# A change to a kernel

A Trainium2 kernel in Tile for eight cores. Each change is traced through the code before it is run; then its result is given, and at the end why.

## The inputs

From the reference program:

~~~python
D_MODEL = 1024
BATCH = 1
SEQ = 256
DEPTH = 2
GRID_W = 64
CTX_LEN = 256
N_FOURIER_GROUPS = 4
FOURIER_GROUP = 128
FOURIER_WIDTH = N_FOURIER_GROUPS * FOURIER_GROUP
N_Q_HEADS = 8
N_KV_HEADS = 2
HEAD_DIM = 64
GROUP = N_Q_HEADS // N_KV_HEADS
ATTN_WIDTH = N_Q_HEADS * HEAD_DIM
KV_WIDTH = N_KV_HEADS * HEAD_DIM
WINDOW = 128
BLOCK = 128
ROPE_BASE = 10000.0
OFF_Q = FOURIER_WIDTH
OFF_K = OFF_Q + ATTN_WIDTH
OFF_V = OFF_K + KV_WIDTH
OFF_G = OFF_V + KV_WIDTH
IN_WIDTH = OFF_G + 2 * D_MODEL
D_FF_DENSE = 2816
N_EXPERTS = 8
TOP_K = 2
D_FF_EXPERT = 3584
N_DENSE = (DEPTH + 1) // 2
N_MOE = DEPTH // 2
N_MOD = 6
EPS = 1e-6
NEG = -1e30
kernel_name = "hybrid_fourier_swa_moe_dit"
_drawn_inputs = setup_float32
def setup_float32(seed: int = 0) -> dict:
    key = jax.random.key(0)
    ks = jax.random.split(key, 21)
    f32 = jnp.float32
    nrm = lambda k, shp, s: jax.random.normal(k, shp, f32) * s
    D = D_MODEL
    return {
        "x": nrm(ks[0], (BATCH, SEQ, D), 1.0),
        "c": nrm(ks[1], (BATCH, D), 1.0),
        "ctx": nrm(ks[2], (BATCH, CTX_LEN, D), 1.0),
        "c_ctx": nrm(ks[3], (D,), 1.0),
        "w_mod": nrm(ks[4], (DEPTH, D, N_MOD * D), 0.5 * D ** -0.5),
        "b_mod": nrm(ks[5], (DEPTH, N_MOD * D), 0.02),
        "norm1_g": 1.0 + nrm(ks[6], (DEPTH, D), 0.02),
        "norm2_g": 1.0 + nrm(ks[7], (DEPTH, D), 0.02),
        "w_in": nrm(ks[8], (DEPTH, D, IN_WIDTH), D ** -0.5),
        "sink": nrm(ks[9], (DEPTH, N_Q_HEADS), 0.5),
        "w_fourier": nrm(ks[10], (DEPTH, FOURIER_WIDTH, D), FOURIER_WIDTH ** -0.5),
        "w_attn": nrm(ks[11], (DEPTH, ATTN_WIDTH, D), ATTN_WIDTH ** -0.5),
        "w_out": nrm(ks[12], (DEPTH, D, D), D ** -0.5),
        "w_gate_d": nrm(ks[13], (N_DENSE, D, D_FF_DENSE), D ** -0.5),
        "w_up_d": nrm(ks[14], (N_DENSE, D, D_FF_DENSE), D ** -0.5),
        "w_down_d": nrm(ks[15], (N_DENSE, D_FF_DENSE, D), D_FF_DENSE ** -0.5),
        "w_router": nrm(ks[16], (N_MOE, D, N_EXPERTS), D ** -0.5),
        "w_gate_e": nrm(ks[17], (N_MOE, N_EXPERTS, D, D_FF_EXPERT), D ** -0.5),
        "w_up_e": nrm(ks[18], (N_MOE, N_EXPERTS, D, D_FF_EXPERT), D ** -0.5),
        "w_down_e": nrm(ks[19], (N_MOE, N_EXPERTS, D_FF_EXPERT, D), D_FF_EXPERT ** -0.5),
        "final_g": 1.0 + nrm(ks[20], (D,), 0.02),
    }
def setup_float32(seed=0):
    import zlib
    import numpy as np
    out = dict(_drawn_inputs(seed))
    spreads = {}
    factors = {'ctx': 2.942, 'norm1_g': 5.73, 'norm2_g': 4.626, 'sink': 8.0, 'final_g': 2.944}
    for name, (base, spread) in spreads.items():
        noise = np.random.default_rng([zlib.crc32(name.encode()), seed]).standard_normal(out[name].shape)
        drawn = base * np.exp(spread * noise) if base else spread * noise
        out[name] = __import__('jax').numpy.asarray(drawn.astype(out[name].dtype))
    for name, factor in factors.items():
        out[name] = (out[name] * factor).astype(out[name].dtype)
    return out
def setup_inputs():
    return {k: jnp.asarray(v).astype(jnp.bfloat16) for k, v in setup_float32(0).items()}
~~~

## The kernel

This version passes the check below. Parts that the changes do not touch are left out, as marked.

~~~python
from contextlib import ExitStack
import math
import ml_dtypes
import numpy as np
import concourse.bass as bass
from concourse import mybir
ALL = ("core_a", "core_b", "hbm")
BF = mybir.dt.bfloat16
F16 = mybir.dt.float16
F32 = mybir.dt.float32
I32 = mybir.dt.int32
ACTF = mybir.ActivationFunctionType
ALU = mybir.AluOpType
AX = mybir.AxisListType
GROUPS = [list(range(8))]
CAP = 96
NEG = -1e30
EPS = 1e-6
# ... lines 19 to 37 left out
def _split16(a):
    hi = a.astype(np.float16)
    lo = (a - hi.astype(np.float64)).astype(np.float16)
    return hi, lo
def _constants():
# ... lines 43 to 50 left out
    m0 = np.where(kk <= qq, 0.0, NEG).astype(np.float32)
    m1 = np.where(kk >= qq, 0.0, NEG).astype(np.float32)
# ... lines 53 to 64 left out
    sc = np.sin(angc) / math.sqrt(128.0)
# ... lines 66 to 72 left out
    cols = (t % 64).astype(np.float32)
# ... lines 74 to 85 left out
def kernel(tc, ins, outs):
# ... lines 87 to 98 left out
    def allgather(dst, src, pattern="R p f -> S p R f"):
        with tc.collective(replica_groups=GROUPS, shared_outs=[dst], sems=1, stream=next_stream()) as cc:
            (recv,) = cc.sems
            inc = cc.remote_dma_broadcast_einops(dst, src, remote_sem=recv, repeat=pattern)
            cc.wait_inc(recv, inc, acquire=[dst])
    def alltoall(dst, src, pattern="R p S f -> S p R f"):
        with tc.collective(replica_groups=GROUPS, shared_outs=[dst], sems=1, stream=next_stream()) as cc:
            (recv,) = cc.sems
            inc = cc.remote_dma_broadcast_einops(dst, src, remote_sem=recv, rearrange=pattern)
            cc.wait_inc(recv, inc, acquire=[dst])
    def reducescatter(dst, src, pattern="R p S f -> S p f"):
        with tc.collective(
            replica_groups=GROUPS, shared_outs=[dst], shared_ins=[src], sems=1, stream=next_stream()
        ) as cc:
            (recv,) = cc.sems
            inc = cc.remote_dma_broadcast_einops(dst, src, remote_sem=recv, reduce=pattern, op=ALU.add)
            cc.wait_inc(recv, inc, acquire=[dst], acquire_for_writing=[src])
    mm = nc.tensor.matmul
    act = nc.scalar.activation
    v = nc.vector
    with ExitStack() as es:
        cp = es.enter_context(tc.sbuf_pool(name="cp", bufs=1))
        e1 = es.enter_context(tc.sbuf_pool(name="e1", bufs=1))
        psum = es.enter_context(tc.psum_pool(name="ps", bufs=1))
        def ps(name, shape, dt=F32, tag="a", bufs=4):
            return psum.tile(shape, dt, name=name, tag=tag, bufs=bufs)
# ... lines 125 to 130 left out
        def load(dst, src, after=None):
            d = nc.sync.dma_start(out=dst, in_=src)
            if after is not None:
                gate(d, after)
            return d
# ... lines 136 to 143 stand in the diff
            return cp.tile([128, n, 256], dt, name=name, tag="t16_%d" % n, bufs=3)
        cvec = cp.tile([128, 2], BF, name="cvec")
        load(cvec[:, 0:1], ins["c"][0, :].rearrange("(p o) -> p o", o=1))
        load(cvec[:, 1:2], ins["c_ctx"][:].rearrange("(p o) -> p o", o=1))
        def load_wm(l, i, after=None):
# ... lines 149 to 158 stand in the diff
            rowsB[0:12, :], ins["b_mod"][:, :].rearrange("l (j d) -> (l j) d", j=6)[:, bass.ds(pid * 128, 128)]
        )
        load(rowsB[12:14, :], ins["norm1_g"][:, bass.ds(pid * 128, 128)])
# ... lines 162 to 170 left out
        identf = tab[:, 512:640]
        rotf = tab[:, 768:896]
        def win_seg(l, w, lo, n, start, after=None):
# ... lines 174 to 176 left out
        def load_win_qkv(l, w, after=None):
            win_seg(l, w, 192, 64, 1024 + (pid // 4) * 64, after)
            win_seg(l, w, 256, 64, 1152 + (pid // 4) * 64, after)
            win_seg(l, w, 128, 64, 512 + pid * 64, after)
        def load_win_ug(l, w, after=None):
            win_seg(l, w, 0, 128, (pid // 2) * 128, after)
# ... lines 183 to 189 stand in the diff
        wgd = pa_pool.tile([128, 8, 352], BF, name="wgd")
        wud = pa_pool.tile([128, 8, 352], BF, name="wud")
        wdd = pa_pool.tile([128, 3, 1024], BF, name="wdd")
        win1 = cp.tile([128, 8, 576], BF, name="win1")
        wfa1 = cp.tile([128, 8, 128], BF, name="wfa1")
        wo1 = cp.tile([128, 8, 128], BF, name="wo1")
        win = [win0, win1]
# ... lines 197 to 204 left out
        epools = {"E": e1}
        def expert_load(n, after=None):
            for _ in range(n):
# ... lines 208 to 223 stand in the diff
                etiles.append(view)
        ev = {}
        sv = cp.tile([128, 4], F16, name="sv")
# ... lines 227 to 229 left out
        v.tensor_scalar(out=tmp2[:], in0=tmp2[:], scalar1=0.5, scalar2=None, op0=ALU.mult)
        v.tensor_copy(sv[:, 0:2], tmp2[:])
        v.tensor_tensor(out=sv[:, 2:4], in0=tmp2[:], in1=sv[:, 0:2], op=ALU.subtract)
# ... lines 233 to 239 stand in the diff
        mhalf = cp.tile([128, 4], F32, name="mhalf")
        nc.gpsimd.memset(mhalf[:], -0.5)
        onesf = cp.tile([128, 128], F32, name="onesf")
        nc.gpsimd.memset(onesf[:], 1.0)
        def own_mods(l, w, j0, nj):
            pmm = ps("pmB", [128, 8, nj, 4])
            for j in range(nj):
                for k in range(8):
                    col = ((j0 + j) % 2) * 1024 + k * 128
# ... lines 249 to 283 left out
        for s in (1, 0):
            tp = ps("tpo", [128, 256], BF, tag="t", bufs=2)
            for t in range(2):
                nc.tensor.transpose(tp[:, t * 128 : (t + 1) * 128], xo[:, 2 * s + t, :], ident)
            xT[s] = pa_pool.tile([128, 256], F32, name="xT%d" % s)
            v.tensor_copy(xT[s][:], tp[:])
        def rstd_rows(name, sm):
            nc.gpsimd.tensor_tensor(out=sm, in0=sm, in1=mhalf[:, 0:2], op=ALU.pow)
            dg = cp.tile([128, 2, 128], F32, name="dg" + name, tag="dg", bufs=2)
            v.tensor_tensor(
                out=dg[:], in0=identf.unsqueeze(1).to_broadcast([128, 2, 128]),
                in1=sm.unsqueeze(2).to_broadcast([128, 2, 128]), op=ALU.mult,
            )
# ... lines 297 to 315 stand in the diff
        def modulated(name, x, rs, gs, sh):
            t = t32("nt" + name)
            v.scalar_tensor_tensor(out=t[:], in0=x[:], scalar=gs, in1=rs[:], op0=ALU.mult, op1=ALU.mult)
            h = t16("h" + name, 2)
            act(h[:, 0, :], t[:], ACTF.Identity, bias=sh)
            ev["h" + name] = v.scalar_tensor_tensor(
                out=h[:, 1, :], in0=t[:], scalar=sh, in1=h[:, 0, :], op0=ALU.add, op1=ALU.subtract
# ... lines 323 to 331 stand in the diff
                for i in range(passes):
                    m_ = mm(
                        pt, w[:, k, lo : lo + n], h[:, k, i, :], start=(k == 0 and i == 0),
                        stop=(k == 7 and i == passes - 1),
# ... lines 336 to 342 stand in the diff
                    for i in range(passes):
                        mm(
                            pv[:, t, :], h[:, k, i, t * 128 : (t + 1) * 128], w[:, k, 256:320],
# ... lines 346 to 351 stand in the diff
            kt = cp.tile([128, 256], F16, name="kt" + name, tag="kt", bufs=3)
            kl = cp.tile([64, 256], F16, name="kl" + name, tag="kl", bufs=3)
            act(kt[0:64, :], src, ACTF.Copy)
            v.tensor_tensor(out=kl[:], in0=src, in1=kt[0:64, :], op=ALU.subtract)
            v.tensor_copy(kt[64:128, :], kt[0:64, :])
            return kt, kl
        def q_split(name, src):
            qt = cp.tile([128, 256], F16, name="qt" + name, tag="qt", bufs=2)
# ... lines 360 to 365 stand in the diff
                proj(p[:], w, 128, 128, h)
                kr = t32("kr%d" % l)
# ... lines 368 to 379 stand in the diff
            t2 = t32("rt2_%d" % l)
            v.tensor_tensor(out=t1[:], in0=p[:], in1=tab[:, 0:256], op=ALU.mult)
            v.tensor_tensor(out=t2[:], in0=psw[:], in1=tab[:, 256:512], op=ALU.mult)
            kr = t32("krl%d" % l)
            v.tensor_tensor(out=t1[0:64, :], in0=t1[0:64, :], in1=t2[0:64, :], op=ALU.add)
            v.tensor_tensor(out=kr[0:64, :], in0=t1[64:128, :], in1=t2[64:128, :], op=ALU.add)
            return q_split("l%d" % l, t1[0:64, :]), k_split("l%d" % l, kr[0:64, :])
        def fo_write(fo, which, src, prec):
            if prec == 2:
# ... lines 389 to 399 stand in the diff
                mm(pab[:, t, :], u[:, 0, sl], cs[:, 0:128], start=True, stop=(prec == 1))
                if prec == 2:
# ... lines 402 to 408 stand in the diff
            seq = []
            for t in range(2):
                for i, base in ((0, 0), (1, 2)):
                    a = slice(64 * i, 64 * i + 64)
                    seq.append((ab[:, 0, t, a], dft[base][t]))
                    if prec == 2:
                        seq.append((ab[:, 0, t, a], dft[base + 1][t]))
                        seq.append((ab[:, 1, t, a], dft[base][t]))
            for n, (a, b) in enumerate(seq):
                mm(pf[:], a, b, start=(n == 0), stop=(n == len(seq) - 1))
            return fo_write(fo, 0, pf[:], prec)
        def scores(name, l, qt, keys, masks):
            nk = 2 * len(keys)
            res = []
            for qi in range(2):
                sp = ps("sp", [128, nk * 128])
                sl = slice(qi * 128, (qi + 1) * 128)
                for i, ((kt, kl), _) in reversed(list(enumerate(keys))):
                    m = masks and i == 0
                    dst = sp[:, i * 256 : (i + 1) * 256]
# ... lines 429 to 447 left out
        def values(name, phs, keys, fo, prec):
            nk = 2 * len(keys)
            po = ps("po", [64, 256])
            for qi in range(2):
# ... lines 452 to 457 left out
                for i in range(nk):
                    for j in range(prec):
                        mm(
                            po[:, sl], keys[i // 2][1][:, j, i % 2, :], ptt[:, i * 128 : (i + 1) * 128],
# ... lines 462 to 467 stand in the diff
                p = ps("pg", [128, 256])
                proj(p[:], w, lo, 128, h, passes)
                g = cp.tile([128, 256], F32, name="g%d%s" % (i, name), tag="gt", bufs=4)
                act(g[:], p[:], ACTF.Tanh, scale=0.5)
                ts.append(g)
            return ts
        def gated(name, tg, pf, pa_):
            y1 = t32("y1" + name)
            y2 = t32("y2" + name)
# ... lines 477 to 484 stand in the diff
                mm(pf[:], wf0[:, r, :], foe[:, r, 0, :], start=(r == 0), stop=(r == 7))
            for r in range(8):
                mm(pa_[:], wa0[:, r, :], foe[:, r, 1, :], start=(r == 0), stop=(r == 7))
            y1, y2 = gated(name, tg, pf, pa_)
            v.tensor_tensor(out=y1[:], in0=y1[:], in1=y2[:], op=ALU.add)
            yb = t16("yb" + name, 2)
# ... lines 491 to 498 stand in the diff
                mm(pf[:], wfa1[0:64, r, :], foe[0:64, r, :], start=(r == 0), stop=(r == 7))
                mm(pa_[:], wfa1[64:128, r, :], foe[64:128, r, :], start=(r == 0), stop=(r == 7))
# ... lines 501 to 512 stand in the diff
        win_seg(0, win0, 0, 128, (pid // 2) * 128, ev["mp0_0"])
        smx = cp.tile([128, 4], F32, name="smx")
        v.tensor_reduce(out=smx[:], in_=ssg[:].rearrange("p r c -> p c r"), axis=AX.X, op=ALU.add)
        hT = [None, None]
        for s in (1, 0):
            rs = rstd_rows("x%d" % s, smx[:, 2 * s : 2 * s + 2])
            h = modulated("x%d" % s, xT[s], rs, gs0[:, s : s + 1], mA[:, 0, s : s + 1])
            hT[s] = gather_pair("hT%d" % s, h, ("P1", "P0")[s])
        g1 = ev["hx0"]
# ... lines 522 to 531 left out
        v.tensor_scalar(out=nsink[:], in0=sinkt[:], scalar1=-1.0, scalar2=None, op0=ALU.mult)
        fo = [t16("fol", 2), t16("foc", 2)]
# ... lines 534 to 540 stand in the diff
        ab = fourier_a("l", win[0], hT[0], 2)
# ... lines 542 to 566 stand in the diff
            nm = "lc"[s]
            po = ps("pout", [128, 256])
            ev["out" + nm] = proj(po[:], wo0, 0, 128, ye[s])
            x1[s] = pa_pool.tile([128, 256], F32, name="x1" + nm)
# ... lines 571 to 613 stand in the diff
                    for i in range(2):
                        mm(
                            pd[:], wdd[0 : mw[m], m, j * 128 : (j + 1) * 128], at[0 : mw[m], m, i, :],
                            start=(m == 0 and i == 0), stop=(m == 2 and i == 1),
                        )
                if j % 2 == 0:
# ... lines 620 to 638 stand in the diff
        load(wfa1[64:128, :, :], ins["w_attn"][1, :, :].rearrange("(r p) c -> p r c", p=64), ev["ffnl1"])
        load(wo1[:], ins["w_out"][1, :, :].rearrange("(r p) c -> p r c", p=128), ev["ffnl1"])
        load(wrb[:], ins["w_router"][0, :, :], ev["ffnl1"])
# ... lines 642 to 664 stand in the diff
        expert_load(1, g4)
        po = mixed1("l1", fol1, tg1)
# ... lines 667 to 696 stand in the diff
        le8 = cp.tile([128, 2, 8], F32, name="le8")
        v.tensor_tensor(out=le8[:], in0=lg[:], in1=onehot[:].unsqueeze(1).to_broadcast([128, 2, 8]), op=ALU.mult)
        le = cp.tile([128, 2], F32, name="le")
        v.tensor_reduce(out=le[:], in_=le8[:], axis=AX.X, op=ALU.add)
        msk = cp.tile([128, 2], F32, name="msk")
# ... lines 702 to 708 left out
        rk = cp.tile([128, 2], F32, name="rk")
# ... lines 710 to 724 left out
        iota = tab[:, 640 : 640 + CAP]
        pmat = cp.tile([128, 2, CAP], BF, name="pmat")
        for t in range(2):
            v.tensor_scalar(
# ... lines 729 to 745 stand in the diff
        smat = cp.tile([CAP, 256], BF, name="smat")
        v.tensor_copy(smat[:], tps[:])
# ... lines 748 to 753 left out
        def up(c):
            g, u = etiles[3 * c], etiles[3 * c + 1]
            pg = ps("peg", [128, 4, CAP])
            pu = ps("peu", [128, 4, CAP])
# ... lines 758 to 763 left out
            th = post[0].tile([128, 4, CAP], F32, name="eth", tag="eth", bufs=2)
# ... lines 765 to 778 left out
        for c in range(7):
# ... lines 780 to 783 left out
            if c in (1, 2):
                expert_load(3)
        down(6, prev)
# ... lines 787 to 793 stand in the diff
            if j % 2 == 0:
                v.tensor_copy(mpart[:, j, :], pj[:])
# ... lines 796 to 802 stand in the diff
        for t in range(2):
# ... lines 804 to 813 stand in the diff
            xv = xg[:, :, t * 128 : (t + 1) * 128]
            if t == 0:
# ... lines 816 to 827 left out
~~~

## The check

Each version is built for the chip and then run in the instruction-level simulator with its race detector on. The run must end, and the outputs must be finite and agree with the reference within bounds. A version can fail by a data race, a semaphore race, a deadlock, NaN or inf, wrong values, a read of memory that it has not written, or a refusal by the build. The simulator fills memory that was never written with NaN and refuses most reads of bytes that still belong to an earlier tile. Tile gives a tile its slot at its first write; tiles of one tag take their slots in the order in which the code first writes them, while other ready work may be reordered; a deadlock over slots is found when the kernel is built.

## Change 1, to the kernel above

~~~diff
--- before.py
+++ after.py
@@ -136,8 +136,11 @@
         pa = tc.sbuf_pool(name="pa", bufs=1)
         pa_pool = pa.__enter__()
         post = [None]
-        def slot(tag, shape, dt, name):
-            return cp.tile(shape, dt, name=name, tag=tag, bufs=1)
+        def slot32(tag, name):
+            return cp.tile([128, 2064], I32, name=name, tag=tag, bufs=1)
+        def slot(tag, n, dt, name):
+            words = 8 * n * (4 if dt == F32 else 2) // 4
+            return slot32(tag, name)[:, 0:words].bitcast(dt).rearrange("p (r c) -> p r c", r=8)
         def t32(name):
             return cp.tile([128, 256], F32, name=name, tag="t32", bufs=6)
         def t16(name, n=1, dt=F16):
@@ -149,10 +152,10 @@
             w = pa_pool.tile([128, 2048], BF, name="wm%d_%d" % (l, i), tag="wm", bufs=3)
             load(w[:], ins["w_mod"][l, :, i * 2048 : (i + 1) * 2048], after)
             return w
-        wms = [[load_wm(0, 0)], []]
         xo = pa_pool.tile([128, 4, 128], BF, name="xo")
         load(xo[:, 2:4, :], ins["ctx"][0, :, :].rearrange("(t p) d -> p t d", p=128))
         load(xo[:, 0:2, :], ins["x"][0, :, :].rearrange("(t p) d -> p t d", p=128))
+        wms = [[load_wm(0, 0)], []]
         pid = nc.sync.partition_id()
         rowsB = cp.tile([16, 128], BF, name="rowsB")
         load(
@@ -183,7 +186,6 @@
             win_seg(l, w, 320, 128, 1280 + pid * 128, after)
             win_seg(l, w, 448, 128, 2304 + pid * 128, after)
         win0 = pa_pool.tile([128, 8, 576], BF, name="win0")
-        load_win_qkv(0, win0)
         wf0 = pa_pool.tile([128, 8, 128], BF, name="wf0")
         wa0 = pa_pool.tile([128, 8, 128], BF, name="wa0")
         wo0 = pa_pool.tile([128, 8, 128], BF, name="wo0")
@@ -208,16 +210,18 @@
                 i = len(etiles)
                 c, kind = divmod(i, 3)
                 tag = eslots[i]
-                pool = epools.get(tag[0], cp)
-                t = pool.tile([128, 4096], BF, name="e%d" % i, tag=tag, bufs=1)
+                if tag[0] == "P":
+                    t = slot32(tag, "e%d" % i)[:, 0:2048].bitcast(BF)
+                else:
+                    t = epools[tag[0]].tile([128, 4096], BF, name="e%d" % i, tag=tag, bufs=1)[:]
                 if kind < 2:
                     src = ins[("w_gate_e", "w_up_e")[kind]][0, 0, :, c * 512 : (c + 1) * 512].rearrange(
                         "(k p) c -> p k c", p=128
                     )
-                    view = t[:].rearrange("p (k c) -> p k c", k=8)
+                    view = t.rearrange("p (k c) -> p k c", k=8)
                 else:
                     src = ins["w_down_e"][0, 0, c * 512 : (c + 1) * 512, :].rearrange("(k p) c -> p k c", p=128)
-                    view = t[:].rearrange("p (k c) -> p k c", k=4)
+                    view = t.rearrange("p (k c) -> p k c", k=4)
                 half_ = view.shape[1] // 2
                 for h in range(2):
                     load(view[:, half_ * h : half_ * (h + 1), :], src[:, half_ * h : half_ * (h + 1), :], after)
@@ -233,7 +237,13 @@
         ssx = cp.tile([128, 4], F32, name="ssx")
         sqj = t32("sqj")
         for t in range(4):
-            act(sqj[:, 0:128], xo[:, t, :], ACTF.Square, scale=1.0 / 32, accum_out=ssx[:, t : t + 1])
+            if t % 2 == 0:
+                act(sqj[:, 0:128], xo[:, t, :], ACTF.Square, scale=1.0 / 32, accum_out=ssx[:, t : t + 1])
+            else:
+                v.scalar_tensor_tensor(
+                    out=sqj[:, 128:256], in0=xo[:, t, :], scalar=1.0 / 1024, in1=xo[:, t, :], op0=ALU.mult, op1=ALU.mult,
+                    accum_out=ssx[:, t : t + 1],
+                )
         v.tensor_scalar(out=ssx[:], in0=ssx[:], scalar1=EPS / 8, scalar2=None, op0=ALU.add)
         ssg = cp.tile([128, 8, 4], F32, name="ssg")
         allgather(ssg[:], ssx[:])
@@ -297,19 +307,51 @@
             rs = ps("pb", [128, 256])
             mm(rs[:], onesf[:], dg[:].rearrange("p t f -> p (t f)"), start=True, stop=True)
             return rs
-        def norm_rstd(name, x):
+        def z_pay(name, x, gs):
+            pay = cp.tile([128, 258], I32, name="zp" + name, tag="zp", bufs=2)
+            hi = pay[:, 0:128].bitcast(F16)
+            act(hi, x[:], ACTF.Copy, scale=gs)
             sq = t32("sq" + name)
             act(sq[:], x[:], ACTF.Square, scale=1.0 / 32)
+            ev["z" + name] = v.scalar_tensor_tensor(
+                out=pay[:, 128:256].bitcast(F16), in0=x[:], scalar=gs, in1=hi, op0=ALU.mult, op1=ALU.subtract
+            )
+            return pay, sq
+        def sumsq(sq, dst):
             pss = ps("pss", [128, 2])
             for t in range(2):
                 mm(pss[:, t : t + 1], sq[:, t * 128 : (t + 1) * 128], onesf[:, 0:1], start=True, stop=True)
-            col = cp.tile([128, 2], F32, name="col" + name, tag="col", bufs=2)
-            ev["col" + name] = v.tensor_scalar(out=col[:], in0=pss[:], scalar1=EPS / 8, scalar2=None, op0=ALU.add)
-            cols = cp.tile([128, 8, 2], F32, name="cols" + name)
-            allgather(cols[:], col[:])
-            sm = cp.tile([128, 2], F32, name="sm" + name, tag="sm", bufs=2)
-            v.tensor_reduce(out=sm[:], in_=cols[:].rearrange("p r c -> p c r"), axis=AX.X, op=ALU.add)
-            return rstd_rows(name, sm[:])
+            return v.tensor_scalar(out=dst, in0=pss[:], scalar1=EPS / 8, scalar2=None, op0=ALU.add)
+        def z_gather(name, paysq, tag):
+            pay, sq = paysq
+            ev["s" + name] = sumsq(sq, pay[:, 256:258].bitcast(F32))
+            g = slot32(tag, "zg" + name)[:].rearrange("p (r c) -> p r c", r=8)
+            allgather(g, pay[:])
+            return g[:, :, 0:256].bitcast(F16).rearrange("p r (i f) -> p r i f", i=2), g[:, :, 256:258].bitcast(F32)
+        def z_rs(name, stats):
+            sm = cp.tile([128, 2], F32, name="sm" + name)
+            v.tensor_reduce(out=sm[:], in_=stats.rearrange("p r c -> p c r"), axis=AX.X, op=ALU.add)
+            rs = rstd_rows(name, sm[:])
+            rsb = cp.tile([128, 256], F32, name="rsb" + name, tag="rsb", bufs=2)
+            act(rsb[:], rs[:], ACTF.Copy)
+            return sm, rsb
+        def gather_shift(name, src, n):
+            g = cp.tile([128, 8, n], F32, name="shg" + name)
+            allgather(g[:], src)
+            hl = cp.tile([128, 8, 2 * n], F16, name="shh" + name)
+            v.tensor_copy(hl[:, :, 0:n], g[:])
+            v.tensor_tensor(out=hl[:, :, n : 2 * n], in0=g[:], in1=hl[:, :, 0:n], op=ALU.subtract)
+            return g, hl
+        def shift_cols(name, shh, segs):
+            p = ps("psc", [128, len(segs), 4])
+            for i, (w, lo, n) in enumerate(segs):
+                for k in range(8):
+                    mm(p[0:n, i, :], w[:, k, lo : lo + n], shh[:, k, :], start=(k == 0), stop=(k == 7))
+            b0 = cp.tile([128, len(segs), 2], F32, name="sb" + name)
+            b = cp.tile([128, len(segs), 2], F32, name="sc" + name)
+            act(b0[:], p[:, :, 2:4], ACTF.Copy)
+            v.tensor_tensor(out=b[:], in0=b0[:], in1=p[:, :, 0:2], op=ALU.add)
+            return b
         def split(hi, lo, x):
             act(hi, x, ACTF.Copy)
             v.tensor_tensor(out=lo, in0=x, in1=hi, op=ALU.subtract)
@@ -323,9 +365,9 @@
             )
             return h
         def gather_pair(name, pay, tag):
-            g = slot(tag, [128, 8, 2, 256], F16, name)
-            allgather(g[:].rearrange("p r i f -> p r (i f)"), pay[:].rearrange("p i f -> p (i f)"))
-            return g
+            g = slot(tag, 512, F16, name)
+            allgather(g, pay[:].rearrange("p i f -> p (i f)"))
+            return g.rearrange("p r (i f) -> p r i f", i=2)
         def proj(pt, w, lo, n, h, passes=2):
             first = None
             for k in range(8):
@@ -336,7 +378,7 @@
                     )
                     first = first or m_
             return first
-        def vproj(name, w, h, passes):
+        def vproj(name, w, h, passes, z=None):
             pv = ps("pv", [128, 2, 64])
             for t in range(2):
                 for k in range(8):
@@ -346,6 +388,13 @@
                             start=(k == 0 and i == 0), stop=(k == 7 and i == passes - 1),
                         )
             vt = cp.tile([128, 2, 2, 64], F16, name=name)
+            if z is not None:
+                sm, row = z
+                for t in range(2):
+                    v.scalar_tensor_tensor(
+                        out=vt[:, 0, t, :], in0=pv[:, t, :], scalar=sm[:, t : t + 1], in1=row, op0=ALU.mult, op1=ALU.add
+                    )
+                return vt
             split(vt[:, 0], vt[:, 1], pv[:])
             return vt
         def k_split(name, src):
@@ -360,6 +409,11 @@
             act(qt[0:64, :], src, ACTF.Copy)
             v.tensor_tensor(out=qt[64:128, :], in0=src, in1=qt[0:64, :], op=ALU.subtract)
             return qt
+        def scaled(name, p, rsb, bias, n=128):
+            t = t32("sc" + name)
+            v.tensor_tensor(out=t[0:n, :], in0=p, in1=rsb[0:n, :], op=ALU.mult)
+            act(t[0:n, :], t[0:n, :], ACTF.Identity, bias=bias)
+            return t
         def qk_ctx(l, w, h, need_q):
             p = ps("pqk", [128, 256])
             if need_q:
@@ -368,12 +422,12 @@
                 act(kr[0:64, :], p[64:128, :], ACTF.Copy)
                 return q_split("c%d" % l, p[0:64, :]), k_split("c%d" % l, kr[0:64, :])
             proj(p[0:64, :], w, 192, 64, h)
-            return None, k_split("c%d" % l, p[0:64, :])
-        def qk_lat(l, w, h):
+            return p
+        def qk_raw(l, w, h):
             p = ps("pqk", [128, 256])
             proj(p[:], w, 128, 128, h)
-            raw = t32("qkraw%d" % l)
-            act(raw[:], p[:], ACTF.Copy)
+            return p
+        def rope_split(l, p, raw):
             psw = ps("psw", [128, 256])
             mm(psw[:], rotf, raw[:], start=True, stop=True)
             t1 = t32("rt1_%d" % l)
@@ -389,11 +443,16 @@
                 act(fo[0:64, which, :], src, ACTF.Copy)
                 return v.tensor_tensor(out=fo[64:128, which, :], in0=src, in1=fo[0:64, which, :], op=ALU.subtract)
             return act(fo[64 * which : 64 * which + 64, 0, :], src, ACTF.Copy)
-        def fourier_a(name, w, h, prec):
+        def fourier_a(name, w, h, prec, z=None):
             p = ps("pu", [128, 256])
             ev["pu_" + name] = proj(p[:], w, 0, 128, h, prec)
             u = t16("u" + name, 2)
-            split(u[:, 0, :], u[:, 1, :], p[:])
+            if z is not None:
+                t = t32("uz")
+                v.tensor_tensor(out=t[:], in0=p[:], in1=z[0][:], op=ALU.mult)
+                act(u[:, 0, :], t[:], ACTF.Identity, bias=z[1])
+            else:
+                split(u[:, 0, :], u[:, 1, :], p[:])
             pab = ps("pab", [128, 2, 128])
             for t in range(2):
                 sl = slice(t * 128, (t + 1) * 128)
@@ -402,7 +461,10 @@
                     mm(pab[:, t, :], u[:, 0, sl], cs[:, 128:256], start=False, stop=False)
                     mm(pab[:, t, :], u[:, 1, sl], cs[:, 0:128], start=False, stop=True)
             ab = cp.tile([128, 2, 2, 128], F16, name="ab" + name, tag="ab", bufs=2)
-            split(ab[:, 0], ab[:, 1], pab[:])
+            if prec == 2:
+                split(ab[:, 0], ab[:, 1], pab[:])
+            else:
+                v.tensor_copy(ab[:, 0], pab[:])
             return ab
         def fourier_b(ab, fo, prec):
             pf = ps("pf", [64, 256])
@@ -462,6 +524,14 @@
                             start=(i == 0 and j == 0), stop=(i == nk - 1 and j == prec - 1),
                         )
             return fo_write(fo, 1, po[:], prec)
+        def zgates(name, ps_, rsb, hbias):
+            ts = []
+            for i in range(2):
+                g = cp.tile([128, 256], F32, name="g%d%s" % (i, name), tag="gt", bufs=4)
+                v.tensor_tensor(out=g[:], in0=ps_[i][:], in1=rsb[:], op=ALU.mult)
+                act(g[:], g[:], ACTF.Tanh, scale=0.5, bias=hbias[i])
+                ts.append(g)
+            return ts
         def gates(name, w, h, passes):
             ts = []
             for i, lo in enumerate((320, 448)):
@@ -477,8 +547,7 @@
             v.scalar_tensor_tensor(out=y1[:], in0=tg[0][:], scalar=1.0, in1=pf[:], op0=ALU.add, op1=ALU.mult)
             v.scalar_tensor_tensor(out=y2[:], in0=tg[1][:], scalar=1.0, in1=pa_[:], op0=ALU.add, op1=ALU.mult)
             return y1, y2
-        def mixed0(name, fo, tg, ftag, ytag):
-            foe = gather_pair("foe" + name, fo, ftag)
+        def mixed0(name, foe, tg, ytag):
             pf = ps("pyf", [128, 256])
             pa_ = ps("pya", [128, 256])
             for r in range(8):
@@ -491,8 +560,8 @@
             split(yb[:, 0, :], yb[:, 1, :], y1[:])
             return gather_pair("ye" + name, yb, ytag)
         def mixed1(name, fo, tg):
-            foe = slot("P4", [128, 8, 256], F16, "foe" + name)
-            allgather(foe[:], fo[:, 0, :])
+            foe = slot("P4", 256, F16, "foe" + name)
+            allgather(foe, fo[:, 0, :])
             pf = ps("pyf", [128, 256])
             pa_ = ps("pya", [128, 256])
             for r in range(8):
@@ -501,12 +570,13 @@
             y1, y2 = gated(name, tg, pf, pa_)
             yb = t16("yb" + name)
             ev["y1"] = v.tensor_tensor(out=yb[:, 0, :], in0=y1[:], in1=y2[:], op=ALU.add)
-            ye = slot("P5", [128, 8, 256], F16, "ye" + name)
-            allgather(ye[:], yb[:, 0, :])
+            ye = slot("P5", 256, F16, "ye" + name)
+            allgather(ye, yb[:, 0, :])
             po = ps("pout", [128, 256])
             for r in range(8):
                 mm(po[:], wo1[:, r, :], ye[:, r, :], start=(r == 0), stop=(r == 7))
             return po
+        load_win_qkv(0, win0, ev["mp0_0"])
         load(tab[:, 0:512], d_tab[:, 0:512], ev["mp0_0"])
         load(tab[:, 640:896], d_tab[:, 640:896], ev["mp0_0"])
         load(sinkt[:], ins["sink"][:, :].rearrange("l o -> (l o)").partition_broadcast(128), ev["mp0_0"])
@@ -534,7 +604,10 @@
         tg = [None, None]
         qc, kc = qk_ctx(0, win[0], hT[1], True)
         vc = vproj("vc0", win[0], hT[1], 2)
-        ql, kl = qk_lat(0, win[0], hT[0])
+        p = qk_raw(0, win[0], hT[0])
+        raw = t32("qkraw0")
+        act(raw[:], p[:], ACTF.Copy)
+        ql, kl = rope_split(0, p, raw)
         vl = vproj("vl0", win[0], hT[0], 2)
         lkeys = [(kl, vl), (kc, vc)]
         sl_ = scores("l0", 0, ql, lkeys, True)
@@ -542,25 +615,30 @@
         wms[0].append(load_wm(0, 1, ev["pu_l"]))
         wms[0].append(load_wm(0, 2, ev["pu_l"]))
         load(wo0[:], ins["w_out"][0, :, :].rearrange("(r p) c -> p r c", p=128), ev["pu_l"])
+        sc_ = scores("c0", 0, qc, [(kc, vc)], False)
         fourier_b(ab, fo[0], 2)
-        sc_ = scores("c0", 0, qc, [(kc, vc)], False)
         g2 = values("l0", sl_, lkeys, fo[0], 2)
         for t_, nm in ((wgd, "w_gate_d"), (wud, "w_up_d")):
             load(t_[:], ins[nm][0, :, :].rearrange("(k p) c -> p k c", p=128), g2)
+        foe = [None, None]
+        foe[0] = gather_pair("foel", fo[0], "P2")
         ab = fourier_a("c", win[0], hT[1], 2)
+        g3 = values("c0", sc_, [(kc, vc)], fo[1], 2)
+        fourier_b(ab, fo[1], 2)
+        foe[1] = gather_pair("foec", fo[1], "P3")
         tg[0] = gates("l", win[0], hT[0], 2)
-        fourier_b(ab, fo[1], 2)
-        ye = [None, None]
-        ye[0] = mixed0("l", fo[0], tg[0], "P2", "P4")
-        g3 = values("c0", sc_, [(kc, vc)], fo[1], 2)
         m0 = own_mods(0, wms[0], 2, 4)
         ga1 = half("ga1_0", m0, 0)
         gs2 = scaled_gain("gs2_0", m0, 2, 14)
         ga2 = half("ga2_0", m0, 3)
+        _, sh20 = gather_shift("a", m0[:, 1, :], 2)
+        ye = [None, None]
+        ye[0] = mixed0("l", foe[0], tg[0], "P4")
         load(wdd[:, 0:2, :], ins["w_down_d"][0, 0:256, :].rearrange("(k p) c -> p k c", p=128), g3)
         load(wdd[0:96, 2, :], ins["w_down_d"][0, 256:352, :], g3)
         for i in range(3):
             wms[1].append(load_wm(1, i, g3))
+        tg[1] = gates("c", win[0], hT[1], 2)
         x1 = [None, None]
         h2e = [None, None]
         def out0(s):
@@ -571,43 +649,63 @@
             v.scalar_tensor_tensor(
                 out=x1[s][:], in0=po[:], scalar=ga1[:, s : s + 1], in1=xT[s][:], op0=ALU.mult, op1=ALU.add
             )
-            rs = norm_rstd("a" + nm, x1[s])
-            h = modulated("a" + nm, x1[s], rs, gs2[:, s : s + 1], m0[:, 1, s : s + 1])
-            h2e[s] = gather_pair("h2e" + nm, h, ("P6", "P7")[s])
-        out0(0)
-        tg[1] = gates("c", win[0], hT[1], 2)
-        ye[1] = mixed0("c", fo[1], tg[1], "P3", "P5")
+            return z_pay("a" + nm, x1[s], gs2[:, s : s + 1])
+        zl = out0(0)
+        ye[1] = mixed0("c", foe[1], tg[1], "P5")
+        h2e[0] = z_gather("al", zl, "P6")
+        mw = [128, 128, 96]
+        fb = shift_cols("f", sh20, [(w_, m * 128, mw[m]) for m in range(3) for w_ in (wgd, wud)])
         m1 = own_mods(1, wms[1], 0, 6)
         gs1b = scaled_gain("gs1_1", m1, 1, 13)
         ga1b = half("ga1_1", m1, 2)
         gs2b = scaled_gain("gs2_1", m1, 4, 15)
         ga2b = half("ga2_1", m1, 5)
-        out0(1)
+        shx = cp.tile([128, 4], F32, name="shx")
+        v.tensor_copy(shx[:, 0:2], m1[:, 0, :])
+        v.tensor_copy(shx[:, 2:4], m1[:, 3, :])
+        shg1, sh1h = gather_shift("b", shx[:], 4)
+        zc = out0(1)
+        h2e[1] = z_gather("ac", zc, "P7")
         x2 = [None, None]
         h1e = [None, None]
-        mw = [128, 128, 96]
         wrb = cp.tile([128, 8], BF, name="wrb")
         onehot = cp.tile([128, 8], F32, name="onehot")
         fg = cp.tile([128, 1024], BF, name="fg")
         def ffn(s):
             nm = "lc"[s]
+            h, stats = h2e[s]
             at = pa_pool.tile([128, 3, 2, 256], F16, name="at" + nm, tag="at", bufs=2)
+            rsb = None
             for m in range(3):
                 w_ = mw[m]
                 pg = ps("pfg", [128, 256])
                 pu = ps("pfu", [128, 256])
-                ev["ffn%s%d" % (nm, m)] = proj(pg[0:w_, :], wgd, m * 128, w_, h2e[s])
-                proj(pu[0:w_, :], wud, m * 128, w_, h2e[s])
-                th = t32("th")
-                act(th[0:w_, :], pg[0:w_, :], ACTF.Tanh, scale=0.5)
+                ev["ffn%s%d" % (nm, m)] = proj(pg[0:w_, :], wgd, m * 128, w_, h)
+                proj(pu[0:w_, :], wud, m * 128, w_, h)
+                if rsb is None:
+                    _, rsb = z_rs("f" + nm, stats)
+                g1 = t32("fg1")
+                u1 = t32("fu1")
+                th = t32("fth")
+                bg = fb[0:w_, 2 * m, s : s + 1]
+                bu = fb[0:w_, 2 * m + 1, s : s + 1]
+                v.tensor_tensor(out=g1[0:w_, :], in0=pg[0:w_, :], in1=rsb[0:w_, :], op=ALU.mult)
+                act(g1[0:w_, :], g1[0:w_, :], ACTF.Identity, bias=bg)
+                act(th[0:w_, :], g1[0:w_, :], ACTF.Tanh, scale=0.5)
+                v.tensor_tensor(out=u1[0:w_, :], in0=pu[0:w_, :], in1=rsb[0:w_, :], op=ALU.mult)
                 v.scalar_tensor_tensor(
-                    out=th[0:w_, :], in0=th[0:w_, :], scalar=1.0, in1=pu[0:w_, :], op0=ALU.add, op1=ALU.mult
+                    out=u1[0:w_, :], in0=u1[0:w_, :], scalar=bu, in1=g1[0:w_, :], op0=ALU.add, op1=ALU.mult
                 )
                 v.scalar_tensor_tensor(
-                    out=th[0:w_, :], in0=th[0:w_, :], scalar=1.0 / 16, in1=pg[0:w_, :], op0=ALU.mult, op1=ALU.mult
+                    out=u1[0:w_, :], in0=th[0:w_, :], scalar=1.0, in1=u1[0:w_, :], op0=ALU.add, op1=ALU.mult
                 )
-                split(at[0:w_, m, 0, :], at[0:w_, m, 1, :], th[0:w_, :])
-            part = slot(("P2", "P3")[s], [128, 8, 256], F32, "part" + nm)
+                act(at[0:w_, m, 0, :], u1[0:w_, :], ACTF.Copy, scale=1.0 / 16)
+                v.scalar_tensor_tensor(
+                    out=at[0:w_, m, 1, :], in0=u1[0:w_, :], scalar=1.0 / 16, in1=at[0:w_, m, 0, :], op0=ALU.mult,
+                    op1=ALU.subtract,
+                )
+                yield
+            part = slot(("P2", "P3")[s], 256, F32, "part" + nm)
             for j in range(8):
                 pd = ps("pd", [128, 256])
                 for m in range(3):
@@ -620,19 +718,20 @@
                     v.tensor_scalar(out=part[:, j, :], in0=pd[:], scalar1=16.0, scalar2=None, op0=ALU.mult)
                 else:
                     act(part[:, j, :], pd[:], ACTF.Copy, scale=16.0)
-            return part
-        def after_ffn(s, part):
-            nm = "lc"[s]
             rsd = pa_pool.tile([128, 256], F32, name="rsd" + nm)
-            reducescatter(rsd[:], part[:])
+            reducescatter(rsd[:], part)
+            yield
             x2[s] = cp.tile([128, 256], F32, name="x2" + nm)
             v.scalar_tensor_tensor(
                 out=x2[s][:], in0=rsd[:], scalar=ga2[:, s : s + 1], in1=x1[s][:], op0=ALU.mult, op1=ALU.add
             )
-            rs = norm_rstd("b" + nm, x2[s])
-            h = modulated("b" + nm, x2[s], rs, gs1b[:, s : s + 1], m1[:, 0, s : s + 1])
-            h1e[s] = gather_pair("h1e" + nm, h, ("P0", "P1")[s])
-        part_l = ffn(0)
+            z = z_pay("b" + nm, x2[s], gs1b[:, s : s + 1])
+            h1e[s] = z_gather("b" + nm, z, ("P0", "P1")[s])
+            yield
+        fl = ffn(0)
+        fc = ffn(1)
+        for _ in range(4):
+            next(fl)
         load_win_qkv(1, win1, ev["ffnl0"])
         load_win_ug(1, win1, ev["ffnl0"])
         load(wfa1[0:64, :, :], ins["w_fourier"][1, :, :].rearrange("(r p) c -> p r c", p=64), ev["ffnl1"])
@@ -642,23 +741,54 @@
         load(onehot[:], d_onehot[bass.ds(pid, 1), :, :].rearrange("o p c -> p (o c)"), ev["ffnl1"])
         load(fg[:], ins["final_g"][:].partition_broadcast(128), ev["ffnl1"])
         expert_load(2, ev["ffnl1"])
-        part_c = ffn(1)
-        after_ffn(0, part_l)
-        after_ffn(1, part_c)
+        next(fc)
+        next(fc)
+        next(fl)
+        next(fc)
+        segs1 = [(win1, 128, 128), (win1, 0, 128), (win1, 320, 128), (win1, 448, 128), (win1, 192, 64)]
+        qb = shift_cols("q", sh1h, segs1)
+        hb = cp.tile([128, 2, 2], F32, name="hb")
+        v.tensor_scalar(out=hb[:], in0=qb[:, 2:4, :], scalar1=0.5, scalar2=None, op0=ALU.mult)
+        next(fc)
+        next(fc)
         pa.__exit__(None, None, None)
         e2 = es.enter_context(tc.sbuf_pool(name="e2", bufs=1, reuse_waits="tile"))
         post[0] = es.enter_context(tc.sbuf_pool(name="post", bufs=1, reuse_waits="tile"))
         epools["F"] = e2
-        expert_load(3, ev["hbl"])
-        expert_load(3, ev["hbc"])
+        expert_load(3, ev["sbl"])
+        expert_load(3, ev["sbc"])
         fol1 = t16("fol1")
-        ql, kl = qk_lat(1, win[1], h1e[0])
-        vl = vproj("vl1", win[1], h1e[0], 1)
-        ab = fourier_a("l1", win[1], h1e[0], 1)
-        tg1 = gates("l1", win[1], h1e[0], 1)
+        h, stats = h1e[0]
+        pq = qk_raw(1, win[1], h)
+        sml, rsl = z_rs("1l", stats)
+        raw = scaled("q1", pq[:], rsl, qb[:, 0, 0:1])
+        ql, kl = rope_split(1, raw, raw)
+        prow = ps("prow", [128, 2, 64])
+        for s in (0, 1):
+            for i in range(2):
+                for k in range(8):
+                    j = 4 * i + s
+                    mm(
+                        prow[:, s, :], sh1h[:, k, j : j + 1].to_broadcast([128, 128]), win1[:, k, 256:320],
+                        start=(i == 0 and k == 0), stop=(i == 1 and k == 7),
+                    )
+        vrow = cp.tile([128, 2, 64], F32, name="vrow")
+        v.tensor_copy(vrow[:], prow[:])
+        vl = vproj("vl1", win[1], h, 1, (sml, vrow[:, 0, :]))
+        ab = fourier_a("l1", win[1], h, 1, (rsl, qb[:, 1, 0:1]))
+        pgs_ = []
+        for lo in (320, 448):
+            p = ps("pg", [128, 256])
+            proj(p[:], win[1], lo, 128, h, 1)
+            pgs_.append(p)
+        tg1 = zgates("l1", pgs_, rsl, [hb[:, 0, 0:1], hb[:, 1, 0:1]])
         fourier_b(ab, fol1, 1)
-        _, kc = qk_ctx(1, win[1], h1e[1], False)
-        vc = vproj("vc1", win[1], h1e[1], 1)
+        h, stats = h1e[1]
+        pk = qk_ctx(1, win[1], h, False)
+        smc, rsc = z_rs("1c", stats)
+        kr = scaled("k1", pk[0:64, :], rsc, qb[0:64, 4, 1:2], 64)
+        kc = k_split("c1", kr[0:64, :])
+        vc = vproj("vc1", win[1], h, 1, (smc, vrow[:, 1, :]))
         lkeys = [(kl, vl), (kc, vc)]
         sl_ = scores("l1", 1, ql, lkeys, True)
         g4 = values("l1", sl_, lkeys, fol1, 1)
@@ -667,30 +797,38 @@
         expert_load(1, ev["y1"])
         x3 = post[0].tile([128, 256], F32, name="x3")
         v.scalar_tensor_tensor(out=x3[:], in0=po[:], scalar=ga1b[:, 0:1], in1=x2[0][:], op0=ALU.mult, op1=ALU.add)
-        rs = norm_rstd("m", x3)
-        expert_load(1, ev["colm"])
-        hf = t32("hf")
-        v.scalar_tensor_tensor(out=hf[:], in0=x3[:], scalar=gs2b[:, 0:1], in1=rs[:], op0=ALU.mult, op1=ALU.mult)
-        v.tensor_scalar(out=hf[:], in0=hf[:], scalar1=m1[:, 3, 0:1], scalar2=None, op0=ALU.add)
         wrf = cp.tile([128, 8], F32, name="wrf")
         v.tensor_copy(wrf[:], wrb[:])
-        pl = ps("pl", [128, 2, 8])
+        zf = t32("zf")
+        v.tensor_scalar(out=zf[:], in0=x3[:], scalar1=gs2b[:, 0:1], scalar2=None, op0=ALU.mult)
+        sq = t32("sqm")
+        act(sq[:], x3[:], ACTF.Square, scale=1.0 / 32)
+        pl = ps("pl", [128, 3, 8])
         pt_ = ps("pth", [128, 2, 128])
-        payi = cp.tile([128, 144], I32, name="pay")
+        payi = cp.tile([128, 154], I32, name="pay")
         for t in range(2):
-            mm(pl[:, t, :], hf[:, t * 128 : (t + 1) * 128], wrf[:], start=True, stop=True)
-            nc.tensor.transpose(pt_[:, t, :], hf[:, t * 128 : (t + 1) * 128], identf)
-        v.tensor_copy(payi[:, 128:144].bitcast(F32), pl[:].rearrange("p t e -> p (t e)"))
+            nc.tensor.transpose(pt_[:, t, :], zf[:, t * 128 : (t + 1) * 128], identf)
+            mm(pl[:, t, :], zf[:, t * 128 : (t + 1) * 128], wrf[:], start=True, stop=True)
+        mm(pl[:, 2, :], m1[:, 3, 0:1].to_broadcast([128, 128]), wrf[:], start=True, stop=True)
+        sumsq(sq, payi[:, 152:154].bitcast(F32))
         g5 = act(payi[:, 0:128].bitcast(BF), pt_[:].rearrange("p t f -> p (t f)"), ACTF.Copy)
-        expert_load(4, g5)
-        payei = post[0].tile([128, 8, 144], I32, name="paye")
+        v.tensor_copy(payi[:, 128:152].bitcast(F32), pl[:].rearrange("p t e -> p (t e)"))
+        expert_load(5, g5)
+        payei = cp.tile([128, 8, 154], I32, name="paye")
         allgather(payei[:], payi[:])
         paye = payei[:].bitcast(BF)
+        lsum = cp.tile([128, 26], F32, name="lsum")
+        v.tensor_reduce(
+            out=lsum[:], in_=payei[:, :, 128:154].bitcast(F32).rearrange("p r c -> p c r"), axis=AX.X, op=ALU.add
+        )
+        smm = cp.tile([128, 2], F32, name="smm")
+        nc.gpsimd.tensor_tensor(out=smm[:], in0=lsum[:, 24:26], in1=mhalf[:, 0:2], op=ALU.pow)
         lg = cp.tile([128, 2, 8], F32, name="lg")
-        v.tensor_reduce(
-            out=lg[:].rearrange("p t e -> p (t e)"),
-            in_=payei[:, :, 128:144].bitcast(F32).rearrange("p r c -> p c r"), axis=AX.X, op=ALU.add,
-        )
+        for t in range(2):
+            v.scalar_tensor_tensor(
+                out=lg[:, t, :], in0=lsum[:, 8 * t : 8 * t + 8], scalar=smm[:, t : t + 1], in1=lsum[:, 16:24],
+                op0=ALU.mult, op1=ALU.add,
+            )
         m8 = cp.tile([128, 2, 8], F32, name="m8")
         for t in range(2):
             v.max(m8[:, t, :], lg[:, t, :])
@@ -729,17 +867,25 @@
                 out=pmat[:, t, :], in0=iota, scalar1=rk[:, t : t + 1], scalar2=msk[:, t : t + 1],
                 op0=ALU.is_equal, op1=ALU.mult,
             )
+        rsm = cp.tile([128, 2], F32, name="rsm")
+        v.tensor_tensor(out=rsm[:], in0=smm[:], in1=msk[:], op=ALU.mult)
+        pmr = cp.tile([128, 2, CAP], BF, name="pmr")
+        for t in range(2):
+            v.tensor_scalar(
+                out=pmr[:, t, :], in0=iota, scalar1=rk[:, t : t + 1], scalar2=rsm[:, t : t + 1],
+                op0=ALU.is_equal, op1=ALU.mult,
+            )
         hs = post[0].tile([128, 8, CAP], BF, name="hs")
         for kh in range(2):
             pgs = ps("pgs", [128, 4, CAP])
             for k4 in range(4):
                 k = kh * 4 + k4
                 for t in range(2):
-                    mm(pgs[:, k4, :], paye[:, k, t * 128 : (t + 1) * 128], pmat[:, t, :], start=(t == 0), stop=(t == 1))
-            if kh == 0:
-                v.tensor_copy(hs[:, 0:4, :], pgs[:])
-            else:
-                act(hs[:, 4:8, :], pgs[:], ACTF.Copy)
+                    mm(pgs[:, k4, :], paye[:, k, t * 128 : (t + 1) * 128], pmr[:, t, :], start=(t == 0), stop=(t == 1))
+            v.tensor_tensor(
+                out=hs[:, 4 * kh : 4 * kh + 4, :], in0=pgs[:],
+                in1=shg1[:, 4 * kh : 4 * kh + 4, 2:3].to_broadcast([128, 4, CAP]), op=ALU.add,
+            )
         tps = ps("tps", [CAP, 256], BF, tag="t", bufs=2)
         for t in range(2):
             nc.tensor.transpose(tps[:, t * 128 : (t + 1) * 128], pmat[:, t, :], ident)
@@ -787,7 +933,7 @@
         ysb = post[0].tile([CAP, 1024], BF, name="ysb")
         act(ysb[:, 0:512], yacc[0][:], ACTF.Copy, scale=csl[:, 0:1])
         v.tensor_scalar(out=ysb[:, 512:1024], in0=yacc[1][:], scalar1=csl[:, 0:1], scalar2=None, op0=ALU.mult)
-        mpart = slot("P2", [128, 8, 256], BF, "mpart")
+        mpart = slot("P2", 256, BF, "mpart")
         for j in range(8):
             pj = ps("pj", [128, 256])
             mm(pj[:], ysb[:, j * 128 : (j + 1) * 128], smat[:], start=True, stop=True)
@@ -796,7 +942,7 @@
             else:
                 act(mpart[:, j, :], pj[:], ACTF.Copy)
         mrs = cp.tile([128, 256], BF, name="mrs")
-        reducescatter(mrs[:], mpart[:])
+        reducescatter(mrs[:], mpart)
         xf = post[0].tile([128, 256], F32, name="xf")
         v.scalar_tensor_tensor(out=xf[:], in0=mrs[:], scalar=ga2b[:, 0:1], in1=x3[:], op0=ALU.mult, op1=ALU.add)
         ptf = ps("ptf", [128, 2, 128])
@@ -804,10 +950,10 @@
             nc.tensor.transpose(ptf[:, t, :], xf[:, t * 128 : (t + 1) * 128], identf)
         xtk = cp.tile([128, 256], BF, name="xtk")
         v.tensor_copy(xtk[:], ptf[:].rearrange("p t f -> p (t f)"))
-        xg = slot("P7", [128, 8, 256], BF, "xg")
-        allgather(xg[:], xtk[:])
-        fjk = slot("P3", [128, 8, 256], BF, "fjk")
-        fot = slot("P0", [128, 8, 256], BF, "fot")
+        xg = slot("P7", 256, BF, "xg")
+        allgather(xg, xtk[:])
+        fjk = slot("P3", 256, BF, "fjk")
+        fot = slot("P0", 256, BF, "fot")
         for t in range(2):
             ss = cp.tile([128, 1], F32, name="fss%d" % t)
             jk = fjk[:, 4 * t : 4 * t + 4, :].rearrange("p a (b c) -> p (a b) c", b=2)
~~~

### Trace

1. Hunks in the diff's order.
 - `slot` becomes a view of `slot32`: I32 [128, 2064] on tags P0 to P7.
 - `wms[0]` and `load_win_qkv(0, ...)` move; the latter is now gated by `ev["mp0_0"]`.
 - `expert_load` views P slots through `bitcast`.
 - Odd `t` of the `ssx` squares goes to VectorE with `accum_out`, into `sqj[:, 128:256]`.
 - `norm_rstd` is replaced by `z_pay`, `sumsq`, `z_gather`, `z_rs`; `gather_shift` and `shift_cols` are new.
 - `vproj` and `fourier_a` get a `z` path; `scaled`, `qk_raw`, `rope_split`, `zgates` are new.
 - `foe` is gathered outside `mixed0`; layer 0 is reordered.
 - `ffn` becomes a generator with unscaled h and the bias `fb`.
 - Layer 1 uses `qb`, `hb`, `vrow`.
 - The router payload grows to 154 words and carries raw logits, shift logits and squares; `pmr` and `shg1` build `hs`.
 - Final slots use the new `slot`.

2. Slot shapes. 2064 = 8 × 258 words, or 8256 bytes. `slot("P2", 256, F32, ..)` takes 8·256·4/4 = 2048 words; `slot(tag, 512, F16, ..)` takes 8·512·2/4 = 2048; `slot("P4", 256, F16, ..)` takes 1024. An expert tile takes 2048 words, which is 4096 BF elements, so `k=8, c=512` fits. `z_gather` uses all 2064, row r holding 256 words of hi/lo and 2 of squares. Eight P tags grow by 64 bytes each, so the views agree.

3. Are names bound before use? `ev["mp0_0"]` is already used by `load(tab[:, 0:512], ...)` at the same place as the moved load. `ev["hbl"]` is replaced by `ev["sbl"]`, set in `z_gather("b" + nm, ...)` through `ev["s" + name]`, reached before the `expert_load(3, ev["sbl"])` line. `ev["colm"]` is gone along with its user; the loads 2+3+3+1+1+5 still sum to 15 before the `c in (1, 2)` loop. `ev["ffnl1"]` is set in the second `next(fl)`; four are made before its users.

4. Run the generators by hand. `fl`: three yields for m = 0, 1, 2, the fourth after `reducescatter`. `fc`: m = 0, 1. `next(fl)`: `x2[0]` and gather into P0. `fc`: m = 2. Then `qb`, then `fc` partial, then `fc` `x2[1]` into P1. Each ends on a `yield`, so no StopIteration. The `rsb` tag with two buffers goes l, c, then `rsl`, `rsc`, whose predecessors are finished by then in code order.

5. PSUM tag "a" with four buffers: the first m of `ffn` holds `pg`, `pu` and then `pb`, three. The router holds `pl`, `pth`, `pss`, three. Layer 1 holds two `pg` tiles and little more. No cycle shows. For `t32` with six: `zl` keeps one `sq` while `mixed0("c")` takes `y1`, `y2`; three of six.

6. Unwritten halves with prec 1: `u[:, 1, :]`, `vt[:, 1]` and `ab[:, 1]` are not written on the `z` path. The readers `mm(pab[:, t, :], u[:, 1, sl], ...)` and `seq.append((ab[:, 1, t, a], ...))` stand under `prec == 2`, and `values` loops `for j in range(prec)`. These readers are shut off for layer 1.

7. `shift_cols`, run for name "f". The segments are `[(w_, m * 128, mw[m]) for m in range(3) for w_ in (wgd, wud)]` with `mw = [128, 128, 96]`, hence six: n = 128, 128, 128, 128, 96, 96. The tile is `ps("psc", [128, 6, 4])`.
 - i = 0: eight matmuls into `p[0:128, 0, :]`.
 - i = 3: eight into `p[0:128, 3, :]`.
 - i = 4 and 5: `mm(p[0:n, i, :], ...)` writes `p[0:96, 4, :]` and `p[0:96, 5, :]`.
 Who writes `p[96:128, 4:6, :]`? No line of the function does: there is no memset, and the loops end there.

8. Does the matmul fill those rows anyway? The width of `w[:, k, lo : lo + n]` is 96, three whole quadrants. The Trainium skill's PSUM page says a matmul reaches the quadrants its output covers, and even inactive partitions of a written quadrant keep their data. Partitions 96 to 127 are quadrant 3, which is not touched.

9. Who reads them? `act(b0[:], p[:, :, 2:4], ACTF.Copy)` reads all 128 partitions and all six segments, so partitions 96 to 127, floats 18, 19 (i = 4) and 22, 23 (i = 5). Then `in1=p[:, :, 0:2]` reads floats 16, 17, 20, 21 there. These are real reads, although every later use is cut: `fb[0:w_, 2 * m, s : s + 1]` stops at 96. The discarded result does not remove the read.

10. What do those bytes hold? `psc` comes from tag "a", four rotating banks. Earlier tiles of that tag, such as `pu`, `pyf` and `pout` with [128, 256] F32, filled partitions 96 to 127 of floats 0 to 255. Whichever bank `psc` gets, the bytes at 64 to 95 of those rows either still belong to an earlier tile or were never written. The simulator refuses the first; the second holds NaN and is an unwritten read as well.

11. The "q" call has the same shape: `(win1, 192, 64)` writes `p[0:64, 4, :]`, and the same full reads take `p[64:128, 4, :]`. The only use is `qb[0:64, 4, 1:2]`. It comes later than "f".

12. Operand legality for the rest. `b` adds SBUF `b0` to one PSUM input; `scaled` and `fourier_a` multiply PSUM by SBUF `rsb`; `hs` adds PSUM `pgs` and SBUF `shg1`: each has at most one PSUM tensor, as the skill's PSUM page requires. The GpSimd `pow` on `smm` is all SBUF. The `prow` groups for s = 0 and s = 1 run one after the other, with `start` only at (i, k) = (0, 0), so neither clears an open sum.

13. Router values: the payload columns 128:152 are 24 logits and 152:154 squares; `lsum` has 26 columns, with 0:16, 16:24 and 24:26 read. `lg` = raw · rstd + shift logits. `shx` column 2 is `m1[:, 3, 0]`, which is `shg1[..., 2:3]`. The algebra agrees.

14. Weighing. Slots, names, generator order and algebra close. The read in `shift_cols` for "f" does not depend on schedule: quadrant 3 of segments 4 and 5 has no writer and is read by ScalarE before VectorE. It precedes the "q" instance. Since the bank was used before, a refusal for another tile's bytes is expected ahead of any NaN check. The total of SBUF cannot be formed from the printed lines. Forecast: the run stops at the `act(b0[:], p[:, :, 2:4], ...)` read.

Verdict before the run: it reads memory that it has not written, or goes out of bounds (chance of passing: 6 in 100).

### Result

The version was refused by the build.

~~~text
AssertionError: matmul output free dimension mismatch: expected 8 (rhs free dimension), but got 4
~~~

## Trying a fix

The message says that a matmul's rhs has 8 free elements and its output 4. `gather_shift` builds `hl` with `2 * n` columns: 4 for `gather_shift("a", m0[:, 1, :], 2)`, but 8 for `gather_shift("b", shx[:], 4)`. The added `p = ps("psc", [128, len(segs), 4])` fixes 4, so "f" agrees and `shift_cols("q", sh1h, segs1)` does not. For "b" the lo half also starts at column 4, while `act(b0[:], p[:, :, 2:4], ...)` would take the hi part of `m1[:, 3, :]`. A repair must take both widths from `shh`, and leave `sh1h` alone as long as `prow` indexes `4 * i + s`. Separately, steps 7 to 11 hold: partitions above `n` are read unwritten, so the reads become per segment.

~~~diff
--- before.py
+++ after.py
@@ -344,5 +344,7 @@
             return g, hl
         def shift_cols(name, shh, segs):
-            p = ps("psc", [128, len(segs), 4])
+            wd = shh[:].shape[2]
+            lo_ = wd // 2
+            p = ps("psc", [128, len(segs), wd])
             for i, (w, lo, n) in enumerate(segs):
                 for k in range(8):
@@ -350,6 +352,7 @@
             b0 = cp.tile([128, len(segs), 2], F32, name="sb" + name)
             b = cp.tile([128, len(segs), 2], F32, name="sc" + name)
-            act(b0[:], p[:, :, 2:4], ACTF.Copy)
-            v.tensor_tensor(out=b[:], in0=b0[:], in1=p[:, :, 0:2], op=ALU.add)
+            for i, (_, _, n) in enumerate(segs):
+                act(b0[0:n, i, :], p[0:n, i, lo_ : lo_ + 2], ACTF.Copy)
+                v.tensor_tensor(out=b[0:n, i, :], in0=b0[0:n, i, :], in1=p[0:n, i, 0:2], op=ALU.add)
             return b
         def split(hi, lo, x):
~~~

For "q" the output now has 8 columns like its rhs, 40 floats in all, well within one bank; hi is read at 0:2 and lo at 4:6. For "f" the columns stay 0:2 and 2:4. Later uses stop at 96 and 64 partitions, and `hb` reads only full segments. The lines after "q" have not been built yet, so a hidden fault in layer 1 or the router, the SBUF total, or accuracy from the BF `pmr` remains possible. A pass is somewhat more likely than not. Chance of passing: 60 in 100.

The patched version was refused by the build.

~~~text
ValueError: Not enough space for pool "pa" with 57 kb per partition, max_allocated=0 in MemoryType.SB. There was 49.40625 kb per partition left
Pool allocated at kernel.py:137
~~~

### A second try, on top of the first

The width fault is gone; an SBUF total that it hid now shows. Pool "pa" asks for 57 kb, the sum of its printed tiles, and 49.40625 remain: 7776 bytes short. The change's line `payei = cp.tile([128, 8, 154], I32, name="paye")` took 4928 bytes from `post`, which opens only after `pa` closes; added `zp` and `rsb` pairs take about 2 kb each. With `payei` back in `post`, 2848 bytes are missing. One buffer each for `zp`, `rsb` and `dg` gives 1032 (likely padded to 1056) + 1024 + 1024. Each next tile of these tags is written only after the code's last use of the previous one, so no cycle arises. In `post`, `ysb` is written after the last read of `paye`, so both can share one slot, sparing 2048 bytes there.

~~~diff
--- before.py
+++ after.py
@@ -300,5 +300,5 @@
         def rstd_rows(name, sm):
             nc.gpsimd.tensor_tensor(out=sm, in0=sm, in1=mhalf[:, 0:2], op=ALU.pow)
-            dg = cp.tile([128, 2, 128], F32, name="dg" + name, tag="dg", bufs=2)
+            dg = cp.tile([128, 2, 128], F32, name="dg" + name, tag="dg", bufs=1)
             v.tensor_tensor(
                 out=dg[:], in0=identf.unsqueeze(1).to_broadcast([128, 2, 128]),
@@ -309,5 +309,5 @@
             return rs
         def z_pay(name, x, gs):
-            pay = cp.tile([128, 258], I32, name="zp" + name, tag="zp", bufs=2)
+            pay = cp.tile([128, 258], I32, name="zp" + name, tag="zp", bufs=1)
             hi = pay[:, 0:128].bitcast(F16)
             act(hi, x[:], ACTF.Copy, scale=gs)
@@ -333,5 +333,5 @@
             v.tensor_reduce(out=sm[:], in_=stats.rearrange("p r c -> p c r"), axis=AX.X, op=ALU.add)
             rs = rstd_rows(name, sm[:])
-            rsb = cp.tile([128, 256], F32, name="rsb" + name, tag="rsb", bufs=2)
+            rsb = cp.tile([128, 256], F32, name="rsb" + name, tag="rsb", bufs=1)
             act(rsb[:], rs[:], ACTF.Copy)
             return sm, rsb
@@ -818,5 +818,5 @@
         v.tensor_copy(payi[:, 128:152].bitcast(F32), pl[:].rearrange("p t e -> p (t e)"))
         expert_load(5, g5)
-        payei = cp.tile([128, 8, 154], I32, name="paye")
+        payei = post[0].tile([128, 8, 154], I32, name="paye", tag="py", bufs=1)
         allgather(payei[:], payi[:])
         paye = payei[:].bitcast(BF)
@@ -934,5 +934,5 @@
                 expert_load(3)
         down(6, prev)
-        ysb = post[0].tile([CAP, 1024], BF, name="ysb")
+        ysb = post[0].tile([CAP, 1024], BF, name="ysb", tag="py", bufs=1)
         act(ysb[:, 0:512], yacc[0][:], ACTF.Copy, scale=csl[:, 0:1])
         v.tensor_scalar(out=ysb[:, 512:1024], in0=yacc[1][:], scalar1=csl[:, 0:1], scalar2=None, op0=ALU.mult)
~~~

The patch frees 8032 to 8008 bytes against 7776 missing, so "pa" should fit with about 0.2 kb over. The pools `e2` and `post` open in the same space; their total depends on left-out tiles, but the shared slot makes `post` smaller than before the change. Single buffers add waits without a cycle in code order. What stays open is a slot deadlock elsewhere, a race, or accuracy, none of which has been run yet. Chance of passing: 60 in 100.

The patched version passed the check.

The pass shows that the widths agree and the pools fit. The three single buffers, the move and the shared slot ran together; the per-segment reads were not tried alone, and nothing ran on a chip. The patch cures both faults. It gives up overlap between successive `zp`, `rsb` and `dg` tiles. Slicing `shh` to two columns per half would also fit, so "A repair must take both widths from `shh`" is too strict. "steps 7 to 11 hold" is false for step 11, whose "q" call does not have the same shape. "took 4928 bytes from `post`" is false: `post` held `[128, 8, 144]`, 4608 bytes.

## Why change 1 failed

The rule that decides the first fault comes from the message: outside the DoubleRow modes, the output of a matmul must be as wide in its free dimension as its moving operand. The lines were safe before the change because neither `gather_shift` nor `shift_cols` existed; `modulated` added the shift to h before the projection.

The second fault has its own rule: pools that are open together share one partition's bytes, so a tile moved from a pool that opens late to one that is open throughout is charged while `pa` is open. Before the change `paye` stood in `post`, which opens after `pa` closes. The move accounts for 4928 of the 7776 missing bytes; the other 2848 are not due to it, and the change also added tiles such as `zp` and `rsb` to `cp`.

On a chip. The build refuses this version, so no program exists and nothing reaches a chip.

The trace in hindsight. What step 7 states is true, but it stopped short. It ran `shift_cols` for "f" alone, wrote down the 4-wide output and the segment heights, and did not set the width of `shh[:, k, :]` beside it. Step 11 then said that the "q" call "has the same shape", which is false: `sh1h` comes from `shx`, `[128, 4]`, so its operand is twice as wide as that of "f". Step 12 is right about the `start` flags of the `prow` sums, but did not use their `j = 4 * i + s`, which reaches columns 0, 1, 4 and 5 and so already shows a tile wider than 4. The forecast of step 14, that the run stops at the `act(b0[:], p[:, :, 2:4], ...)` read, is false: the build refused the "q" matmul, so there was no run.

Putting `2 * n` beside the literal `4` for both callers would have shown the mismatch before the run.

The reads of steps 7 to 10, of `p` rows that no matmul of the call writes, are in the printed lines, but the build stopped first, so no run showed them as a failure. The patched version does not have them: it reads `p[0:n, i, ...]` segment by segment.

Step 14 left the SBUF total open. The trace counted the growth of the P slots, but listed neither the new `zp` and `rsb` buffers as space nor the move of `payei` from `post` to `cp`. Such a list would have shown the risk, though not the exact shortfall.

To carry over. When a new helper takes a width as a parameter but a partner helper hard-codes it, work out the operand and output widths of each matmul for every caller, not only the first. When a change adds tiles or buffers, or moves a tile to another pool, list which pools are open at the same time and add the bytes there.
